# A change to a kernel

A Trainium2 kernel in raw Bass. Each change is traced through the code before it is run; then its result is given, and at the end why.

## The inputs

From the reference program:

~~~python
D_MODEL = 1024
BATCH = 1
SEQ = 256
DEPTH = 2
HEAD_DIM = 64
SWA_Q_HEADS = 8
SWA_KV_HEADS = 2
SWA_WINDOW = 128
SB_HEADS = 8
SB_Q_BLOCK = 128
MOBA_HEADS = 8
MOBA_BLOCK = 256
MOBA_TOPK = 3
MOBA_Q_CHUNK = 16
BRANCH_WIDTH = 512
N_BRANCHES = 3
D_FF = 2816
CONV_WIDTH = 3
ROPE_THETA = 10000.0
RMS_EPS = 1e-6
IN_SIZES = (
    SWA_Q_HEADS * HEAD_DIM, SWA_KV_HEADS * HEAD_DIM, SWA_KV_HEADS * HEAD_DIM,
    SB_HEADS * HEAD_DIM, SB_HEADS * HEAD_DIM, SB_HEADS * HEAD_DIM,
    MOBA_HEADS * HEAD_DIM, MOBA_HEADS * HEAD_DIM, MOBA_HEADS * HEAD_DIM,
    N_BRANCHES * D_MODEL,
)
D_IN = sum(IN_SIZES)
CHUNK = 64
Q_BLOCK = 128
ROPE_BASE = 10000.0
LN_EPS = 1e-5
NEG = -1e30
RET_HEADS = 4
RET_DIM = 64
RET_W = RET_HEADS * RET_DIM
MLA_HEADS = 8
MLA_NOPE = 64
MLA_ROPE = 32
MLA_V = 64
MLA_Q_RANK = 256
MLA_KV_RANK = 128
MLA_W = MLA_HEADS * MLA_V
MLSTM_HEADS = 4
MLSTM_DIM = 64
MLSTM_W = MLSTM_HEADS * MLSTM_DIM
MLSTM_CONV = 4
MIX_W = RET_W + MLA_W + MLSTM_W
TOP_K = 2
def setup_inputs(seed=0):
    out = dict(first_inputs(seed))
    for name, value in second_inputs(seed + 1).items():
        if name != "x":
            out[name + "_2"] = value
    return out
def setup_inputs(seed=0):
    import zlib
    import numpy as np
    out = dict(_drawn_inputs(seed))
    spreads = {}
    factors = {'norm_mix': 2.988,
     'sinks': 4.243,
     'conv_b': 4.336,
     'ret_gn_w_2': 27.938,
     'mla_q_norm_w_2': 8.0,
     'mla_kv_norm_w_2': 8.0,
     'mlstm_conv_b_2': 7.128,
     'mlstm_b_i_2': 24.879,
     'mlstm_gn_w_2': 32.802,
     'ln1_w_2': 3.454,
     'ln1_b_2': 3.196,
     'ln2_w_2': 3.613,
     'ln2_b_2': 3.276}
    for name, (base, spread) in spreads.items():
        noise = np.random.default_rng([zlib.crc32(name.encode()), seed]).standard_normal(out[name].shape)
        drawn = base * np.exp(spread * noise) if base else spread * noise
        out[name] = jnp.asarray(drawn.astype(out[name].dtype))
    for name, factor in factors.items():
        out[name] = (out[name] * factor).astype(out[name].dtype)
    return out
~~~

## The kernel

This version passes the check below. Parts that the changes do not touch are left out, as marked.

~~~python
import itertools
from contextlib import ExitStack, contextmanager
import numpy as np
import concourse.bass as bass
from concourse import mybir
F32 = mybir.dt.float32
F32R = mybir.dt.float32r
I32 = mybir.dt.int32
ALU = mybir.AluOpType
ACT = mybir.ActivationFunctionType
AX = mybir.AxisListType
P = 128
S = 256
TT = S // P
D = 1024
KT = D // P
DEPTH = 2
# ... lines 18 to 20 left out
N_EXP = 8
CH = 2048
RAW = 6
AHEAD = 3
NEG = -1e30
# ... lines 26 to 31 stand in the diff
                 "x_turned": 1, "y_free": 1}
FREE_AT_START.update({f"bank_free{i}": 1 for i in range(8)})
class Waits:
# ... lines 35 to 43 left out
    def next(self, sem, n=1):
        return self._count(sem.name, n, FREE_AT_START.get(sem.name, 0))
    def reuse(self, sem):
        return self._count("reuse " + sem.name, 1, 0)
    def all_free(self, sem):
        return self._count("reuse " + sem.name, 0, FREE_AT_START[sem.name])
    def skip(self, sem, n):
        self._count(sem.name, n, 0)
    def product_done(self, behind=0):
# ... lines 53 to 55 left out
        before, turns, chunk, rings = dict(self.passed), dict(self.turns), self.chunk, self.rings
# ... lines 57 to 82 left out
    at, out = 0, {}
# ... lines 84 to 87 left out
SHARED_TABLES = [("ident", P), ("rot64", P), ("cos64", S), ("sin64", S)]
A_TABLES, A_COLS = table_columns(SHARED_TABLES + [
    ("band", S), ("causal", S), ("before01", 3 * P), ("before", 3 * P), ("tri", P), ("ones", P)])
B_TABLES, B_COLS = table_columns(SHARED_TABLES + [
# ... lines 92 to 97 left out
COUNT = 12
UNITS = 12
# ... lines 100 to 102 left out
class Memory:
    def __init__(self, nc, ctx):
        def sb(name, shape, dt=F32):
            return ctx.enter_context(nc.sbuf_tensor(name, shape, dt))
        def sem(name):
            return ctx.enter_context(nc.semaphore(name))
# ... lines 109 to 117 left out
        self.nat = sb("nat", [P, TT, D])
        self.arena = sb("arena", [P, 7680])
# ... lines 120 to 123 left out
        self.small = sb("small", [P, 256])
        self.units = sb("units", [P, COUNT + 1], I32)
        self.places = sb("places", [P, 2 * TT], I32)
        self.token_rows = nc.dram_tensor("token_rows", (UNITS * P, D), F32, kind="Internal").ap()
        self.unit_rows = nc.dram_tensor("unit_rows", (UNITS * P, D), F32, kind="Internal").ap()
        self.zeros = sb("zeros", [P, P], F32R)
        self.bank = [ctx.enter_context(nc.psum_tensor(f"bank{i}", [P, 512], F32))[:] for i in range(8)]
# ... lines 131 to 134 left out
        self.to_act = [sem(f"to_act{i}") for i in range(8)]
        self.to_dve = [sem(f"to_dve{i}") for i in range(8)]
        self.free = [sem(f"bank_free{i}") for i in range(8)]
# ... lines 138 to 144 left out
        self.rows2_loaded = sem("rows2_loaded")
# ... lines 146 to 148 left out
        self.rstd_in = sem("rstd_in")
        self.rstd = sem("rstd")
# ... lines 151 to 184 left out
        self.picks_ready = sem("picks_ready")
        self.x_here = sem("x_here")
        self.result_ready = sem("result_ready")
        self.h_rows = sem("h_rows")
        self.y_rows = sem("y_rows")
        self.blank = sem("blank")
        self.blanked = sem("blanked")
        self.places_ready = sem("places_ready")
        self.scattered = sem("scattered")
        self.x_rows = sem("x_rows")
# ... lines 195 to 200 stand in the diff
        self.logw_ready = sem("logw_ready")
        self.gate_in = sem("gate_in")
        self.gate_out = sem("gate_out")
# ... lines 204 to 212 left out
    def tab(self, tables, name, a=0, b=None):
        lo, hi = tables[name]
        return self.tables[:, lo + a:hi if b is None else lo + b]
class Engine:
    def __init__(self, nc, mem, engine, isa, before=None):
        self.nc, self.m, self.eng, self.isa = nc, mem, engine, isa
        self.w = before.w if before else Waits(engine)
class Tensor(Engine):
    def __init__(self, nc, mem, engine, isa, before=None):
# ... lines 222 to 224 left out
    def bank(self, b):
        if b in self.known:
            self.known.remove(b)
        else:
            self.eng.wait_ge(self.m.free[b], self.w.reuse(self.m.free[b]))
        return self.m.bank[b]
    def chunk(self):
        slot, _, number = self.w.take()
# ... lines 233 to 262 left out
        bank, zeros = self.bank(b), self.m.zeros[:]
# ... lines 264 to 266 left out
    def used(self, last):
        last.then_inc(self.m.w_used, 1)
    def stay_warm(self, n=WARM):
        bank, zeros = self.bank(0), self.m.zeros[:]
        for _ in range(n):
# ... lines 272 to 274 left out
        bank, zeros = self.bank(0), self.m.zeros[:]
        for _ in range(WARM):
# ... lines 277 to 280 left out
        for half in range(2):
# ... lines 282 to 296 left out
        bank = self.bank(b)
# ... lines 298 to 301 left out
    def turn_rows(self, src, banks, ident, tiles=KT):
# ... lines 303 to 312 left out
        bank = self.bank(b)
        last = self.isa.matmul(bank[:, 0:n * S], rot, src, start=True, stop=True)
        last.then_inc(m.to_dve[b], 1)
    def scores(self, b, parts):
        bank = self.bank(b)
        for at, q0, n in ((0, 0, P), (P, P, S)):
# ... lines 319 to 325 left out
        bank = self.bank(b)
# ... lines 327 to 388 left out
class Scalar(Engine):
    def settle(self):
        self.eng.drain()
    def split(self, n=1):
        m = self.m
        for _ in range(n):
            slot, loads, _ = self.w.take()
            self.eng.wait_ge(m.raw_full[slot], loads * 16)
            self.isa.copy(m.w_hi[:, slot, :], m.raw[:, slot, :]).then_inc(m.hi_ready, 1)
    def squares(self, halves=(0, 1)):
        m = self.m
        for half in halves:
# ... lines 401 to 423 left out
    def exp_pair(self, pair, sinks):
        m = self.m
        first = 4 * (pair % 2)
# ... lines 427 to 457 left out
class Vector(Engine):
    def settle(self):
        self.eng.drain()
    def split(self, n=1):
        m = self.m
        for _ in range(n):
            slot, _, number = self.w.take()
            self.eng.wait_ge(m.hi_ready, number + 1)
            self.isa.tensor_tensor(m.w_lo[:, slot, :], m.raw[:, slot, :], m.w_hi[:, slot, :].bitcast(F32),
                                   ALU.subtract).then_inc(m.lo_ready, 1)
    def low_half(self, half, banks, hi, lo, scales=None):
# ... lines 469 to 506 left out
    def maxima(self, h, mask, first, banks=4):
# ... lines 508 to 517 left out
        last.then_inc(m.free[b], 1)
    def subtrahends(self, pair, mask, scale, sink=None, banks=4):
        m = self.m
        self.scale = scale
        first = 4 * (pair % 2)
# ... lines 523 to 533 left out
    def divided(self, pair, sink=None):
        m = self.m
        first = 4 * (pair % 2)
# ... lines 537 to 565 left out
    def oT_low(self, pair, tile0, out=(6, 7)):
# ... lines 567 to 569 left out
        self.isa.tensor_tensor(m.oT_lo[:, tile0 + pair, :], m.bank[b][:, 0:S],
                               m.oT_hi[:, tile0 + pair, :].bitcast(F32), ALU.subtract).then_inc(m.free[b], 1)
class Pool(Engine):
# ... lines 573 to 581 stand in the diff
                self.isa.indirect_dma_start(m.token_rows, bass.IndirectOffsetOnAxis(m.places[:, i:i + 1], 0),
                                            m.x[:, t, :], None).then_inc(m.scattered, 16)
        self.eng.wait_ge(m.scattered, w.next(m.scattered, 16 * 2 * TT))
        with w.repeat(units, POOL_UNIT) as u:
            self.eng.wait_ge(m.x_turned, w.reuse(m.x_turned))
            self.eng.dma_start(x_rows(m), m.token_rows[bass.ds(u * P + P, P)]).then_inc(m.x_rows, 16)
            self.eng.wait_ge(m.y_rows, w.next(m.y_rows))
# ... lines 589 to 598 stand in the diff
        n = a[1] - a[0]
        self.eng.wait_ge(m.rstd_in, self.w.next(m.rstd_in))
        self.isa.tensor_tensor(m.small[:, b:b + n], m.small[:, a[0]:a[1]], m.small[:, HALF:HALF + n], ALU.pow) \
            .then_inc(m.rstd, 1)
# ... lines 603 to 624 left out
class TensorA(Tensor):
    def layer(self, layer):
        m, w = self.m, self.w
        ident, rot = m.tab(A_TABLES, "ident"), m.tab(A_TABLES, "rot64")
# ... lines 629 to 651 left out
        for part, _ in enumerate(self.unit(4, 0)):
            if part == 3:
                self.eng.wait_ge(m.oT_ready, w.next(m.oT_ready))
        for part, _ in enumerate(self.unit(5, 4)):
# ... lines 656 to 661 left out
    def two_by_halves(self, banks, src, turn_banks, ident, roots=None):
# ... lines 663 to 665 left out
        for i, bank in enumerate(banks):
# ... lines 667 to 672 left out
        for i, (bank, c) in enumerate(zip(banks, chunks)):
# ... lines 674 to 679 left out
        for half in range(2):
# ... lines 681 to 705 left out
        last = self.rows([m.bank[4], m.bank[5]], c, D, hid, 2, 0, total, opened=j > 0)
# ... lines 707 to 724 left out
    def inputs(self, job):
        m, hT = self.m, (self.m.hT_hi, self.m.hT_lo)
        kind, _, b = job
# ... lines 728 to 732 left out
        bank, c = self.bank(b), self.chunk()
# ... lines 734 to 740 left out
    def stick_beside_inputs(self, rot):
# ... lines 742 to 758 left out
        def rotation(job):
            _, tile, _ = job
# ... lines 761 to 794 left out
        for half in range(2):
# ... lines 796 to 832 left out
        last = self.rows([m.bank[4], m.bank[5]], c, D, hid, 2, 0, total, opened=True)
# ... lines 834 to 882 left out
    def turned_half(self, half, banks, hi, scales=None):
# ... lines 884 to 886 left out
        for _ in range(n):
# ... lines 888 to 996 left out
def gate_rows(m, t):
    return a_tile(m, GATE_ROWS + 2 * t, 2)
# ... lines 999 to 1006 left out
class VectorA(Vector):
    def layer(self, layer):
# ... lines 1009 to 1021 left out
        first = 1 if layer == 0 else 0
# ... lines 1023 to 1072 left out
        last = self.isa.tensor_copy(m.roots(0), row)
# ... lines 1074 to 1078 left out
    def scaled_out(self, job, behind=0):
        m = self.m
        _, tile, b = job
# ... lines 1082 to 1091 left out
    def stick_beside_inputs(self, tile0, cos, sin):
        m = self.m
        neg = m.tab(A_TABLES, "before")
        def rope(job):
            _, tile, _ = job
# ... lines 1097 to 1161 left out
        at = BIASES[u // 2] * S + 512 * (u % 2)
# ... lines 1163 to 1173 left out
        half = u % 2
# ... lines 1175 to 1184 left out
    def add_half(self, half, products=None):
# ... lines 1186 to 1210 left out
    def hidden(self, p, j, ahead=0):
        m = self.m
        gate = hidden_gate(m).rearrange("p (a b) -> p a b", a=2)
        value = hidden_value(m)
        s = j % 3
        for b, dst, half in ((2 * p, gate, 0), (2 * p + 1, value, 1)):
# ... lines 1217 to 1244 left out
B_MIXER = 17
UNIT = 6 * EXP_STEPS
FIXED = DEPTH * (A_LAYER + B_MIXER) + 3 * FF_SUBS + 1
SHARED = B_TABLES["rot32"][0]
ALPHA = (2 * DEPTH) ** 0.25
LN1, LN2 = 0, 2 * D
QKV_NORM, GN, CONV4, BIAS_I, BIAS_F, B_PARAMS = 0, 3, 7, 27, 28, 29
ST, MV, VAR, RSTD8 = 96, 80, 64, 72
# ... lines 1253 to 1274 left out
class TensorB(TensorA):
    def mixer(self):
        m, w = self.m, self.w
        ident = m.tab(B_TABLES, "ident")
# ... lines 1279 to 1285 left out
        for half in range(2):
            self.used(self.rows(banks, self.chunk(), 384, hT, 4, 4 * half, KT, n=384))
        bank = self.bank(4)
# ... lines 1289 to 1309 left out
        self.used(self.rows([self.bank(1), self.bank(0)], c, D, ckv, 1, 0, 1, col=512))
# ... lines 1311 to 1318 left out
        bank = self.bank(b)
# ... lines 1320 to 1380 left out
    def states(self, ident):
# ... lines 1382 to 1421 left out
        self.used(products(acc[1], chunk, LATENT, False, which=(3,)))
# ... lines 1423 to 1425 left out
        products(acc[1], chunk, OTHERS, True, (0,)).then_inc(m.to_dve[2], 1)
        self.used(products(acc[1], chunk, OTHERS, True, (1,)))
    def key_rows(self, q, k, heads):
        m = self.m
        for h in heads:
# ... lines 1431 to 1433 left out
            self.isa.matmul(bank[:, S:S + P], kh[:, P:S], qh[:, P:S], start=False, stop=True,
                            skip_group_check=True).then_inc(m.to_dve[h], 1)
    def out_rows(self, v_of, n, to):
        m = self.m
        banks = [self.bank(6), self.bank(7)]
        for h in range(4):
# ... lines 1440 to 1443 left out
            first = mm(banks[0][:, at], pt[:, 0:P], v_of(0, h), start=True, stop=True, skip_group_check=True)
            mm(banks[1][:, at], pt[:, P:S], v_of(0, h), start=True, stop=False, skip_group_check=True)
            last = mm(banks[1][:, at], pt[:, S:S + P], v_of(1, h), start=False, stop=True, skip_group_check=True)
        first.then_inc(to[0], 1)
        last.then_inc(to[1], 1)
    def route(self):
        m, w = self.m, self.w
        logits = [self.bank(b)[:, 0:N_EXP] for b in range(TT)]
        self.used(self.rows(logits, self.chunk(), N_EXP, (m.hT_hi, m.hT_lo), KT, 0, KT, n=N_EXP))
        self.eng.wait_ge(m.selected, w.next(m.selected))
        bank = self.bank(2)
        below, ones = m.tab(B_TABLES, "below"), m.tab(B_TABLES, "ones")
# ... lines 1456 to 1460 left out
        mm(bank[:, 16:24], ones, sel[0], start=True, stop=False, skip_group_check=True)
        mm(bank[:, 16:24], ones, sel[1], start=False, stop=True, skip_group_check=True).then_inc(m.placed, 1)
    def experts(self):
# ... lines 1464 to 1486 stand in the diff
        for j, b in enumerate((6, 7)):
            bank = self.bank(b)
            for k in range(4 * j, 4 * j + 4):
                for t in range(TT):
                    last = self.isa.matmul(bank[:, (k % 4) * P:(k % 4 + 1) * P], m.x[:, t, k * P:(k + 1) * P],
                                           picks(m, t), start=t == 0, stop=t == TT - 1, skip_group_check=True)
            last.then_inc(m.to_act[b], 1)
    def turn_unit_rows(self):
# ... lines 1495 to 1497 left out
        for k in range(KT):
            last = self.isa.transpose(banks[k // 4][:, (k % 4) * P:(k % 4 + 1) * P], x_rows(m)[:, k * P:(k + 1) * P],
                                      m.tab(B_TABLES, "ident"))
            if k == 3:
                last.then_inc(m.to_act[6], 1)
        last.then_inc(m.to_act[7], 1)
    def rows_up(self, b):
        m = self.m
        bank = self.bank(b)
        for half in range(2):
            self.used(self.rows([bank], self.chunk(), 512, (m.hT_hi, m.hT_lo), 4, 4 * half, KT))
    def turn_hidden(self):
        m = self.m
        self.eng.wait_ge(m.h_rows, self.w.next(m.h_rows))
        bank = self.bank(2)
        for k in range(4):
# ... lines 1514 to 1520 stand in the diff
        if step == 0:
            for b in (4, 5):
                self.bank(b)
        for c in range(2):
            if between and c:
                between()
            chunk = self.chunk()
            hid = tuple(a[:, at + 2 * c:at + 2 * c + 2, 0:P] for a in (m.oT_hi, m.oT_lo))
            for half in range(2):
                last = self.rows([m.bank[4 + half]], chunk, D, hid, 2, 0, 2 if step == EXP_STEPS - 1 and c else 3,
# ... lines 1531 to 1543 stand in the diff
    return m.probs[:, :, :].rearrange("p a b -> p (a b)")[:, 0:D]
def route_part(m, i, n=16):
    return m.arena[:, ROUTE + 16 * i:ROUTE + 16 * i + n]
def chosen(m, t):
    return route_part(m, 0)[:, 8 * t:8 * t + 8]
class ScalarB(ScalarA):
    def mixer(self, layer):
# ... lines 1551 to 1557 left out
        for t in range(TT):
# ... lines 1559 to 1564 left out
            self.eng.drain().then_inc(m.free[6 + t], 1)
# ... lines 1566 to 1584 left out
        self.isa.activation(l, l, ACT.Exp, scale=-1.0)
        self.settle()
        self.isa.activation(l, l, ACT.Ln, bias=1.0).then_inc(m.l_ready, 1)
# ... lines 1588 to 1635 left out
        for t in range(TT):
            self.eng.wait_ge(m.to_act[6 + t], w.next(m.to_act[6 + t]))
# ... lines 1638 to 1646 left out
        for t in range(TT):
            self.isa.activation(m.nat[:, t, 768:D], m.bank[4 + t][:, S:2 * S], ACT.Sigmoid).then_inc(m.free[4 + t], 1)
# ... lines 1649 to 1652 left out
    def conv_rows_out(self, b, i):
        m = self.m
        self.eng.wait_ge(m.w_used, self.w.product_done())
        self.isa.activation(conv_rows(m, i), m.bank[b], ACT.Copy).then_inc(m.free[b], 1)
        self.eng.drain().then_inc(m.conv_raw, 1)
    def decays(self, h):
        m = self.m
        bank, e = M_BANKS[h], decays(m, h)
        self.eng.wait_ge(m.to_act[bank], self.w.next(m.to_act[bank]))
# ... lines 1662 to 1664 left out
        last.then_inc(m.free[bank], 1)
# ... lines 1666 to 1674 left out
    def hidden(self, p, ahead=0):
# ... lines 1676 to 1680 left out
        self.eng.drain().then_inc(m.free[2 * p], 1)
        self.split(1 + ahead)
        self.eng.wait_ge(m.hid, self.w.next(m.hid))
        self.isa.copy(m.oT_hi[:, 2 * p:2 * p + 2, :], hidden_value(m)).then_inc(m.hid_hi, 1)
    def experts(self):
        m, w = self.m, self.w
        self.high_turned((0, 1, 2, 3), m.hT_hi)
        self.split(1)
        self.eng.wait_ge(m.d_ready, w.next(m.d_ready))
        d = route_part(m, 10, 2)
# ... lines 1691 to 1712 stand in the diff
            self.split(4)
            self.eng.wait_ge(m.w_used, self.w.product_done(1))
            self.eng.wait_ge(m.y_free, self.w.reuse(m.y_free))
            for half in range(2):
# ... lines 1717 to 1722 stand in the diff
        self.eng.wait_ge(m.w_used, self.w.product_done())
        self.isa.activation(g_rows(m), m.bank[0], ACT.Silu).then_inc(m.silu_done, 1)
        self.eng.drain().then_inc(m.free[0], 1)
    def hidden_turned(self, at=0):
        m = self.m
        self.eng.wait_ge(m.to_act[2], self.w.next(m.to_act[2]))
        self.isa.copy(m.oT_hi[:, at:at + 4, 0:P], by_head(m.bank[2])).then_inc(m.hid_hi, 1)
    def gathered(self):
        m = self.m
        for j, b in enumerate((6, 7)):
            self.eng.wait_ge(m.to_act[b], self.w.next(m.to_act[b]))
            self.isa.copy(m.hT_hi[:, 4 * j:4 * j + 4, 0:P], by_head(m.bank[b])).then_inc(m.act_hi, 1)
def decays(m, h):
    return m.arena[:, B_EXP + (h % 2) * 512:B_EXP + (h % 2) * 512 + 384]
class VectorB(VectorA):
    def normed_start(self):
# ... lines 1739 to 1747 left out
        self.eng.wait_ge(m.rstd, self.w.next(m.rstd))
# ... lines 1749 to 1752 left out
    def mixer(self, layer):
# ... lines 1754 to 1764 left out
        self.eng.drain().then_inc(m.rstd_in, 1)
        self.split(1)
        self.eng.wait_ge(m.rstd, w.next(m.rstd))
# ... lines 1768 to 1774 left out
        for i, at, bias in ((2, GATE_I, BIAS_I), (0, GATE_F, BIAS_F)):
            last = self.isa.tensor_scalar(gate_row(m, i), m.bank[4][at:at + 4, 0:S], par[at:at + 4, bias:bias + 1], None,
                                          ALU.add)
        last.then_inc(m.free[4], 1)
# ... lines 1779 to 1904 left out
    def head_stats(self, rows):
# ... lines 1906 to 1912 left out
        mv = m.small[:, MV:MV + 16].rearrange("p (i two) -> p i two", two=2)
        self.isa.tensor_scalar(m.small[:, VAR:VAR + 8], mv[:, :, 1], 1e-5, None, ALU.add).then_inc(m.rstd_in, 1)
    def head_norm(self, rows_of, col):
        m = self.m
        self.eng.wait_ge(m.rstd, self.w.next(m.rstd))
# ... lines 1918 to 1924 left out
    def scaled_half(self, half, banks, tokens=range(TT)):
        m = self.m
        c = slice(512 * half, 512 * half + 512)
        for t in tokens:
            b = banks[t]
            self.isa.scalar_tensor_tensor(m.x[:, t, c], m.x[:, t, c], ALPHA, m.bank[b], ALU.mult, ALU.add) \
                .then_inc(m.free[b], 1)
# ... lines 1932 to 1935 left out
    def normed_by_tokens(self, at, loaded, banks):
        m, w = self.m, self.w
        halves = (slice(0, 512), slice(512, D))
        def centered(t, c):
            self.isa.scalar_tensor_tensor(m.x[:, t, c], m.x[:, t, c], m.small[:, MV + 2 * t:MV + 2 * t + 1],
                                          m.arena[:, at + c.start:at + c.stop], ALU.subtract, ALU.mult)
        def finished(t, c):
            return self.isa.scalar_tensor_tensor(m.x[:, t, c], m.x[:, t, c], m.small[:, RSTD8 + t:RSTD8 + t + 1],
                                                 m.arena[:, at + D + c.start:at + D + c.stop], ALU.mult, ALU.add)
        for t in range(TT):
            if t == 0:
                self.eng.wait_ge(m.to_dve[banks[0]], w.next(m.to_dve[banks[0]]))
# ... lines 1948 to 1953 left out
            self.isa.tensor_scalar(m.small[:, VAR + t:VAR + t + 1], m.small[:, MV + 2 * t + 1:MV + 2 * t + 2], 1e-5, None,
                                   ALU.add).then_inc(m.rstd_in, 1)
            if t == 0:
                self.eng.wait_ge(loaded, w.next(loaded, 16))
                for c in halves:
                    centered(t, c)
        self.eng.wait_ge(m.rstd, w.next(m.rstd))
        finished(0, halves[0])
        centered(1, halves[0])
        self.settle()
        self.eng.wait_ge(m.rstd, w.next(m.rstd))
        finished(1, halves[0]).then_inc(m.nat_ready, 1)
        centered(1, halves[1])
# ... lines 1967 to 1994 stand in the diff
        self.hidden(0)
        with w.repeat((FF_SUBS - 1) // 2, DVE_SWIGLU_TURN):
# ... lines 1997 to 1999 left out
        self.eng.wait_ge(m.to_dve[4], w.next(m.to_dve[4]))
        self.scaled_half(0, (4, 5))
        self.normed_by_tokens(LN2, m.rows2_loaded, (6, 7))
    def hidden(self, p, ahead=0):
# ... lines 2004 to 2012 left out
        self.isa.tensor_tensor(m.oT_lo[:, 2 * p:2 * p + 2, :], hidden_value(m), m.oT_hi[:, 2 * p:2 * p + 2, :].bitcast(F32),
                               ALU.subtract).then_inc(m.hid_ready, 1)
        self.eng.drain().then_inc(m.free[2 * p + 1], 1)
    def route(self):
# ... lines 2017 to 2021 left out
        tt, ts = self.isa.tensor_tensor, self.isa.tensor_scalar
        sel, lg, gate, place = (route_part(m, i) for i in (0, 1, 2, 3))
        best, second, tmp = (route_part(m, i) for i in (4, 5, 6))
# ... lines 2025 to 2027 left out
        after, better, greater = (a.rearrange("p (t e j) -> p t e j", t=TT, e=8) for a in eights)
        for t in range(TT):
            self.isa.tensor_copy(lg[:, 8 * t:8 * t + 8], m.bank[t][:, 0:8]).then_inc(m.free[t], 1)
        slots = m.tab(B_TABLES, "slots")
        def by_tile(a):
            return a.rearrange("p (t e) -> p t e", t=TT)
        shape = [P, TT, 8, 8]
        mine, other = (by_tile(lg).unsqueeze(a).to_broadcast(shape) for a in (3, 2))
# ... lines 2036 to 2059 left out
        tt(d, vals[:, 2:4], vals[:, 0:2], ALU.subtract).then_inc(m.d_ready, 1)
        self.eng.wait_ge(m.placed, w.next(m.placed))
        self.isa.scalar_tensor_tensor(place, m.bank[2][:, 0:16], 1.0, sel, ALU.add, ALU.mult)
        self.isa.tensor_copy(counts, m.bank[2][:, 16:24]).then_inc(m.free[2], 1)
        self.settle()
        ts(place, place, -1.0, None, ALU.add)
        self.settle()
# ... lines 2067 to 2093 stand in the diff
        tt, ts = self.isa.tensor_tensor, self.isa.tensor_scalar
        place, best, second, beyond = (route_part(m, i) for i in (3, 4, 5, 6))
        d, s, rank = route_part(m, 10, 2), route_part(m, 11, 4), route_part(m, 14, 8)
        slots = m.tab(B_TABLES, "slots")
        eights = m.arena[:, ROUTE + 256:ROUTE + 384]
        start, further, rows = eights[:, 0:8], eights[:, 8:16], eights[:, 16:32]
# ... lines 2100 to 2110 stand in the diff
        self.settle()
        tt(rows, rows, beyond, ALU.add)
        self.settle()
        tt(chosen_rows[:, 0:16], best, rows, ALU.mult)
        tt(chosen_rows[:, 16:32], second, rows, ALU.mult)
# ... lines 2116 to 2120 left out
        self.eng.wait_ge(m.e_ready, w.next(m.e_ready))
        ts(s[:, 0:2], d, 1.0, None, ALU.add)
        self.settle()
# ... lines 2124 to 2129 stand in the diff
            self.eng.wait_ge(m.act_hi, self.w.next(m.act_hi))
            self.isa.tensor_tensor(m.hT_lo[:, 4 * j:4 * j + 4, 0:P], by_head(m.bank[b]),
                                   m.hT_hi[:, 4 * j:4 * j + 4, 0:P].bitcast(F32), ALU.subtract).then_inc(m.free[b], 1)
        self.eng.drain().then_inc(m.x_here, 1)
    def hidden_rows(self):
        m = self.m
        self.settle()
        self.eng.wait_ge(m.silu_done, self.w.next(m.silu_done))
        self.eng.wait_ge(m.w_used, self.w.product_done())
        self.isa.tensor_tensor(h_rows(m), g_rows(m), m.bank[1], ALU.mult).then_inc(m.h_rows, 1)
        self.eng.drain().then_inc(m.free[1], 1)
    def hidden_turned(self, at=0):
        m = self.m
        self.eng.wait_ge(m.hid_hi, self.w.next(m.hid_hi))
        self.isa.tensor_tensor(m.oT_lo[:, at:at + 4, 0:P], by_head(m.bank[2]), m.oT_hi[:, at:at + 4, 0:P].bitcast(F32),
                               ALU.subtract).then_inc(m.hid_ready, 1)
        self.eng.drain().then_inc(m.free[2], 1)
# ... lines 2147 to 2186 stand in the diff
ACT_SWIGLU_TURN = {"hid": 2, "chunks": 6}
DVE_SWIGLU_TURN = {"silu_done": 2, "hid_hi": 2, "chunks": 6}
PE_UNIT = {
    "reuse bank_free0": 7, "reuse bank_free1": 7, "reuse bank_free2": 7,
    "reuse bank_free4": 1, "reuse bank_free5": 1, "reuse bank_free6": 1, "reuse bank_free7": 1,
    "hid_ready": 7, "x_rows": 16, "x_here": 1, "h_rows": 7, "chunks": 42}
ACT_UNIT = {"to_act2": 7, "to_act6": 1, "to_act7": 1, "reuse h_rows": 7, "reuse y_free": 1, "chunks": 42}
DVE_UNIT = {"act_hi": 2, "silu_done": 7, "hid_hi": 7, "chunks": 42}
POOL_UNIT = {"reuse x_turned": 1, "y_rows": 1, "y_stored": 16}
def program(nc, inp, out):
    with ExitStack() as ctx:
# ... lines 2198 to 2200 left out
        def _(sp):
            w = Waits(sp)
            w.rings = 0
            sp.dma_start(m.x[:], inp["x"][0].rearrange("(t p) d -> p t d", p=P)).then_inc(m.x_loaded, 16)
            def load(chunk):
# ... lines 2206 to 2212 stand in the diff
            before = (DEPTH * A_LAYER + B_MIXER) // RAW + 1
            load(0)
            sp.dma_start(m.tables[:, 0:SHARED], inp["tables_a"][:, 0:SHARED]).then_inc(m.shared_loaded, 16)
            sp.dma_start(m.all_cols[:], inp["cols_a"]).then_inc(m.cols_loaded, 16)
            for j in range(1, RAW):
                load(j)
            with w.repeat(before - 1, {"chunks": RAW}) as i:
                for j in range(RAW):
                    load(i * RAW + (RAW + j))
            sp.wait_ge(m.blank, w.next(m.blank))
            for c in range(before * RAW, FIXED + RAW):
                load(c)
                if blanks:
# ... lines 2226 to 2237 stand in the diff
            sp.wait_ge(m.stored, w.next(m.stored, 16 * TT))
        @block.gpsimd
        def _(pool):
# ... lines 2241 to 2244 left out
            for sem in [m.hi_ready, m.lo_ready, m.w_used, m.probs_turned, m.weighed, m.h_rows, m.x_turned, m.y_free] + m.free:
# ... lines 2246 to 2264 left out
            for layer in range(DEPTH):
                e.power((CMS, CMS + 4), CRS)
                e.power((VAR, VAR + 8), RSTD8)
                e.power((VAR, VAR + 8), RSTD8)
                for at, loaded in ((LN1, m.rows_loaded), (LN2, m.rows2_loaded)):
                    pool.dma_start(m.arena[:, at:at + 2 * D], inp["norms"][layer, at:at + 2 * D].partition_broadcast(P)) \
                        .then_inc(loaded, 16)
                for t in range(TT):
                    e.power((VAR + t, VAR + t + 1), RSTD8 + t)
                if layer == 0:
                    for t in range(TT):
# ... lines 2276 to 2282 stand in the diff
            a.split(1)
            act.wait_ge(m.cols_loaded, 16)
            for layer in range(DEPTH):
# ... lines 2286 to 2293 left out
        def _(dve):
# ... lines 2295 to 2310 left out
        def _(pe):
# ... lines 2312 to 2340 left out
    before = i[:, None] < i[None, :]
# ... lines 2342 to 2344 left out
        ident=np.eye(P), rot64=rotation(DH // 2), cos64=cos, sin64=sin,
        band=np.concatenate([window, causal], 1), causal=np.concatenate([0 * one, causal], 1),
        before01=np.concatenate([before, one, before], 1),
        before=np.concatenate([np.where(before, 0.0, NEG), 0 * one, np.where(before, 0.0, NEG)], 1),
# ... lines 2349 to 2375 left out
    for half in range(2):
# ... lines 2377 to 2398 left out
    before = i[:, None] < i[None, :]
# ... lines 2400 to 2416 left out
    def add(w, k):
        out.extend(chunk_of(w[a:a + k]) for a in range(0, w.shape[0], k))
# ... lines 2419 to 2445 left out
        for half in range(2):
# ... lines 2447 to 2495 left out
~~~

## The check

Each version is built for the chip and then run in the instruction-level simulator with its race detector on. The run must end, and the outputs must be finite and agree with the reference within bounds. A version can fail by a data race, a semaphore race, a deadlock, NaN or inf, wrong values, a read of memory that it has not written, or a refusal by the build. The simulator fills memory that was never written with NaN and refuses most reads of bytes that still belong to an earlier tile.

## Change 1, to the kernel above

~~~diff
--- before.py
+++ after.py
@@ -26,6 +26,7 @@
 SCALE = DH**-0.5
 FF_SUBS = D_FF // 256
 EXP_STEPS = D_EXP // 512
+LAST_EXPERT = N_EXP - 1
 A_LAYER = 15 + 18 + 6 + 3 * FF_SUBS
 assert A_LAYER % RAW == 0
 FREE_AT_START = {"hi_ready": RAW, "lo_ready": RAW, "w_used": RAW, "probs_turned": 4, "weighed": 2, "h_rows": 1,
@@ -195,6 +196,9 @@
         self.x_turned = sem("x_turned")
         self.y_stored = sem("y_stored")
         self.y_free = sem("y_free")
+        self.y_last = sem("y_last")
+        self.picks_turned = sem("picks_turned")
+        self.shares_used = sem("shares_used")
         self.shares = [sem(f"shares{t}") for t in range(TT)]
         self.n_ready = sem("n_ready")
         self.lom_ready = sem("lom_ready")
@@ -573,9 +577,9 @@
     def experts(self):
         m, w = self.m, self.w
         self.eng.wait_ge(m.units_ready, w.next(m.units_ready))
-        units = self.isa.value_load(m.units[0:1, COUNT:COUNT + 1], min_val=8, max_val=11)
+        units = self.isa.value_load(m.units[0:1, COUNT:COUNT + 1], min_val=7, max_val=10)
         self.eng.wait_ge(m.places_ready, w.next(m.places_ready))
-        self.eng.wait_ge(m.blanked, w.next(m.blanked, 16 * (UNITS - 1 + UNITS - N_EXP)))
+        self.eng.wait_ge(m.blanked, w.next(m.blanked, 16 * (UNITS - 1 + UNITS - LAST_EXPERT)))
         for which in range(2):
             for t in range(TT):
                 i = 2 * which + t
@@ -589,10 +593,13 @@
             self.eng.dma_start(m.unit_rows[bass.ds(u * P, P)], y_rows(m)).then_inc(m.y_stored, 16)
             self.eng.wait_ge(m.y_stored, w.next(m.y_stored, 16))
             self.eng.sem_inc(m.y_free, 1)
+        self.eng.wait_ge(m.x_turned, w.reuse(m.x_turned))
         for t in range(TT):
+            if t:
+                self.eng.wait_ge(m.shares_used, w.next(m.shares_used))
             for which in range(2):
                 i = 2 * which + t
-                self.isa.indirect_dma_start(share(m, which, t), None, m.unit_rows,
+                self.isa.indirect_dma_start(share(m, which), None, m.unit_rows,
                                             bass.IndirectOffsetOnAxis(m.places[:, i:i + 1], 0)).then_inc(m.shares[t], 16)
     def power(self, a, b):
         m = self.m
@@ -1464,23 +1471,47 @@
         m, w = self.m, self.w
         self.gather()
         self.eng.wait_ge(m.units_ready, w.next(m.units_ready))
-        units = self.isa.value_load(m.units[0:1, COUNT:COUNT + 1], min_val=8, max_val=11)
+        units = self.isa.value_load(m.units[0:1, COUNT:COUNT + 1], min_val=7, max_val=10)
         self.eng.wait_ge(m.x_here, w.next(m.x_here))
         with w.repeat(units, PE_UNIT):
-            self.rows_up(0)
-            self.rows_up(1)
-            for step in range(EXP_STEPS - 2):
-                self.rows_up(0)
-                self.turn_hidden()
-                self.rows_up(1)
-                self.rows_down(step)
-            self.rows_up(0)
-            self.turn_hidden()
-            self.rows_up(1)
+            self.unit_steps()
             self.turn_unit_rows()
             self.rows_down(EXP_STEPS - 2, self.turn_hidden, m.x_turned)
             self.rows_down(EXP_STEPS - 1)
             self.eng.wait_ge(m.x_here, w.next(m.x_here))
+        self.unit_steps(self.turn_picks)
+        self.rows_down(EXP_STEPS - 2, self.turn_hidden)
+        self.rows_down(EXP_STEPS - 1, ends=(m.to_act[4], m.to_act[5]))
+        self.rows_to_tokens()
+    def unit_steps(self, first=lambda: None):
+        self.rows_up(0)
+        self.rows_up(1)
+        first()
+        for step in range(EXP_STEPS - 2):
+            self.rows_up(0)
+            self.turn_hidden()
+            self.rows_up(1)
+            self.rows_down(step)
+        self.rows_up(0)
+        self.turn_hidden()
+        self.rows_up(1)
+    def turn_picks(self):
+        m = self.m
+        self.eng.wait_ge(m.picks_ready, self.w.next(m.picks_ready))
+        bank = self.bank(3)
+        for t in range(TT):
+            last = self.isa.transpose(bank[:, t * P:(t + 1) * P], picks(m, t), m.tab(B_TABLES, "ident"))
+        last.then_inc(m.to_act[3], 1)
+    def rows_to_tokens(self):
+        m = self.m
+        self.eng.wait_ge(m.picks_turned, self.w.next(m.picks_turned))
+        for t in range(TT):
+            for half in range(2):
+                if t == 0:
+                    self.eng.wait_ge(m.y_last, self.w.next(m.y_last))
+                b = TOKEN_BANKS[2 * t + half]
+                self.isa.matmul(self.bank(b), turned_picks(m, t), y_rows(m)[:, 512 * half:512 * half + 512],
+                                start=True, stop=True).then_inc(m.to_dve[b], 1)
     def gather(self):
         m = self.m
         self.eng.wait_ge(m.picks_ready, self.w.next(m.picks_ready))
@@ -1514,7 +1545,7 @@
             last = self.isa.transpose(bank[:, k * P:(k + 1) * P], h_rows(m)[:, k * P:(k + 1) * P],
                                       m.tab(B_TABLES, "ident"))
         last.then_inc(m.to_act[2], 1)
-    def rows_down(self, step, between=None, behind=None):
+    def rows_down(self, step, between=None, behind=None, ends=None):
         m = self.m
         at = LAST_HIDDEN if step == EXP_STEPS - 1 else 0
         self.eng.wait_ge(m.hid_ready, self.w.next(m.hid_ready))
@@ -1531,13 +1562,17 @@
                                  col=512 * half, opened=step > 0 or c > 0)
                 if behind is not None and c == half == 0:
                     last.then_inc(behind, 1)
-            self.used(last)
+                if ends is not None and c:
+                    last.then_inc(ends[half], 1)
+            if ends is None or c == 0:
+                self.used(last)
 def arena_part(at, n):
     return lambda m, t=0: m.arena[:, at + t * n:at + (t + 1) * n]
-picks = arena_part(0, P)
+picks, turned_picks = arena_part(0, P), arena_part(2 * P, P)
 g_rows, h_rows = arena_part(768, 512), arena_part(1280, 512)
 ROUTE = 4 * D + 48
 LAST_HIDDEN = 4
+TOKEN_BANKS = (0, 1, 3, 6)
 def x_rows(m):
     return m.nat[:, 0, :]
 def y_rows(m):
@@ -1691,22 +1726,11 @@
         self.isa.activation(d, d, ACT.Exp).then_inc(m.e_ready, 1)
         self.gathered()
         self.eng.wait_ge(m.units_ready, w.next(m.units_ready))
-        units = self.isa.value_load(m.units[0:1, COUNT:COUNT + 1], min_val=8, max_val=11)
+        units = self.isa.value_load(m.units[0:1, COUNT:COUNT + 1], min_val=7, max_val=10)
         self.eng.preload_act_table(ACT.Silu)
         self.split(1)
         with w.repeat(units, ACT_UNIT):
-            self.split(1)
-            self.gate_rows()
-            self.split(2)
-            for _ in range(EXP_STEPS - 2):
-                self.split(2)
-                self.gate_rows()
-                self.hidden_turned()
-                self.split(4)
-            self.split(2)
-            self.gate_rows()
-            self.hidden_turned()
-            self.split(2)
+            self.unit_steps()
             self.gathered()
             self.split(1)
             self.hidden_turned(LAST_HIDDEN)
@@ -1717,6 +1741,33 @@
                 self.isa.copy(y_rows(m)[:, 512 * half:512 * half + 512], m.bank[4 + half]) \
                     .then_inc(m.free[4 + half], 1)
             self.eng.drain().then_inc(m.y_rows, 1)
+        self.unit_steps(self.picks_out)
+        self.split(1)
+        self.hidden_turned(LAST_HIDDEN)
+        self.split(1)
+        self.eng.wait_ge(m.y_free, self.w.reuse(m.y_free))
+        for half in range(2):
+            self.eng.wait_ge(m.to_act[4 + half], self.w.next(m.to_act[4 + half]))
+            self.isa.copy(y_rows(m)[:, 512 * half:512 * half + 512], m.bank[4 + half]).then_inc(m.y_last, 1)
+    def unit_steps(self, first=lambda: None):
+        self.split(1)
+        self.gate_rows()
+        self.split(2)
+        first()
+        for _ in range(EXP_STEPS - 2):
+            self.split(2)
+            self.gate_rows()
+            self.hidden_turned()
+            self.split(4)
+        self.split(2)
+        self.gate_rows()
+        self.hidden_turned()
+        self.split(2)
+    def picks_out(self):
+        m = self.m
+        self.eng.wait_ge(m.to_act[3], self.w.next(m.to_act[3]))
+        self.isa.copy(m.arena[:, 2 * P:4 * P], m.bank[3][:, 0:2 * P]).then_inc(m.free[3], 1)
+        self.eng.drain().then_inc(m.picks_turned, 1)
     def gate_rows(self):
         m = self.m
         self.eng.wait_ge(m.h_rows, self.w.reuse(m.h_rows))
@@ -1967,28 +2018,6 @@
         finished(0, halves[1])
         self.settle()
         finished(1, halves[1]).then_inc(m.nat_ready, 1)
-    def row_stats(self, half):
-        m = self.m
-        for t in range(TT):
-            i = ST + 12 * t + 6 * half
-            self.isa.bn_stats(m.small[:, i:i + 6], m.x[:, t, 512 * half:512 * half + 512])
-    def layer_norm(self, at, ready):
-        m = self.m
-        self.settle()
-        for t in range(TT):
-            self.isa.bn_aggr(m.small[:, MV + 2 * t:MV + 2 * t + 2], m.small[:, ST + 12 * t:ST + 12 * t + 12])
-        self.settle()
-        mv = m.small[:, MV:MV + 4].rearrange("p (i two) -> p i two", two=2)
-        self.isa.tensor_scalar(m.small[:, VAR:VAR + 2], mv[:, :, 1], 1e-5, None, ALU.add).then_inc(m.rstd_in, 1)
-        self.eng.wait_ge(m.rstd, self.w.next(m.rstd))
-        self.eng.wait_ge(m.rows2_loaded, self.w.next(m.rows2_loaded, 16))
-        for t in range(TT):
-            x = m.x[:, t, :]
-            self.isa.scalar_tensor_tensor(x, x, m.small[:, MV + 2 * t:MV + 2 * t + 1], m.arena[:, at:at + D],
-                                          ALU.subtract, ALU.mult)
-            self.settle()
-            self.isa.scalar_tensor_tensor(x, x, m.small[:, RSTD8 + t:RSTD8 + t + 1], m.arena[:, at + D:at + 2 * D],
-                                          ALU.mult, ALU.add).then_inc(ready, 1)
     def feed_forward(self):
         m, w = self.m, self.w
         self.low_turned((0, 1, 2, 3), m.hT_hi, m.hT_lo)
@@ -2067,27 +2096,28 @@
         for t in range(TT):
             self.isa.tensor_scalar(picks(m, t), slots, place[:, 8 * t:8 * t + 1], None, ALU.is_equal)
         self.eng.drain().then_inc(m.picks_ready, 1)
-        full, rank = (route_part(m, i, 8) for i in (13, 14))
+        full, rank, from_last = (route_part(m, i, 8) for i in (13, 14, 15))
         ts(full, counts, float(P), None, ALU.is_gt)
-        self.isa.tensor_copy(m.units[:, 0:8], slots[:, 0:8])
-        self.isa.tensor_scalar(m.units[:, 11:12], slots[:, 0:1], 0.0, None, ALU.mult)
+        self.isa.tensor_copy(m.units[:, 0:LAST_EXPERT], slots[:, 0:LAST_EXPERT])
+        self.isa.tensor_scalar(m.units[:, 10:12], slots[:, 0:2], 0.0, float(LAST_EXPERT), ALU.mult, ALU.add)
         self.settle()
         one = m.tab(B_TABLES, "ones")[:, 0:8]
         self.isa.tensor_tensor_scan(rank, one, full, 0.0, ALU.mult, ALU.add)
         self.settle()
-        ts(m.units[:, COUNT:COUNT + 1], rank[:, 7:8], 8.0, None, ALU.add)
+        ts(m.units[:, COUNT:COUNT + 1], rank[:, 7:8], float(LAST_EXPERT), None, ALU.add)
+        ts(from_last, slots[:, 0:8], -float(LAST_EXPERT), None, ALU.add)
         shape = [P, 3, 8]
         mine = eights[1][:, 0:24].rearrange("p (k e) -> p k e", k=3)
         tt(mine, rank.unsqueeze(1).to_broadcast(shape), slots[:, 1:4].unsqueeze(2).to_broadcast(shape), ALU.is_equal)
         self.settle()
         tt(mine, mine, full.unsqueeze(1).to_broadcast(shape), ALU.mult)
         self.settle()
-        tt(mine, mine, slots[:, 0:8].unsqueeze(1).to_broadcast(shape), ALU.mult)
+        tt(mine, mine, from_last.unsqueeze(1).to_broadcast(shape), ALU.mult)
         self.settle()
         rests = eights[2][:, 0:3]
         self.isa.tensor_reduce(rests, mine, AX.X, ALU.add)
         self.settle()
-        self.isa.tensor_copy(m.units[:, 8:11], rests)
+        ts(m.units[:, LAST_EXPERT:LAST_EXPERT + 3], rests, float(LAST_EXPERT), None, ALU.add)
         self.eng.drain().then_inc(m.units_ready, 1)
     def rows_of_tokens(self):
         m, w = self.m, self.w
@@ -2100,11 +2130,12 @@
         chosen_rows, at = eights[:, 32:64], eights[:, 64:68]
         def by_tile(a):
             return a.rearrange("p (t e) -> p t e", t=TT)
-        self.isa.scalar_tensor_tensor(further, rank, 6.0, slots[:, 0:8], ALU.add, ALU.subtract)
-        ts(start, slots[:, 0:8], float(P), None, ALU.mult)
+        ts(start[:, 0:LAST_EXPERT], slots[:, 0:LAST_EXPERT], float(P), None, ALU.mult)
+        ts(start[:, LAST_EXPERT:8], rank[:, 7:8], float(LAST_EXPERT), float(P), ALU.add, ALU.mult)
+        ts(further, rank, LAST_EXPERT - 2.0, float(P), ALU.add, ALU.mult)
         ts(beyond, place, P - 0.5, None, ALU.is_gt)
         self.settle()
-        ts(further, further, float(P), None, ALU.mult)
+        tt(further, further, start, ALU.subtract)
         tt(by_tile(rows), by_tile(place), start.unsqueeze(1).to_broadcast([P, TT, 8]), ALU.add)
         self.settle()
         tt(by_tile(beyond), by_tile(beyond), further.unsqueeze(1).to_broadcast([P, TT, 8]), ALU.mult)
@@ -2124,6 +2155,12 @@
         self.isa.reciprocal(s[:, 0:2], s[:, 0:2])
         self.settle()
         tt(s[:, 2:4], s[:, 0:2], d, ALU.mult)
+        self.settle()
+        share7 = route_part(m, 9, 4)
+        tt(share7[:, 0:2], s[:, 0:2], by_tile(best)[:, :, LAST_EXPERT], ALU.mult)
+        tt(share7[:, 2:4], s[:, 2:4], by_tile(second)[:, :, LAST_EXPERT], ALU.mult)
+        self.settle()
+        tt(share7[:, 0:2], share7[:, 0:2], share7[:, 2:4], ALU.add)
     def gathered(self):
         m = self.m
         for j, b in enumerate((6, 7)):
@@ -2147,40 +2184,92 @@
     def experts(self):
         m, w = self.m, self.w
         self.eng.wait_ge(m.units_ready, w.next(m.units_ready))
-        units = self.isa.value_load(m.units[0:1, COUNT:COUNT + 1], min_val=8, max_val=11)
+        units = self.isa.value_load(m.units[0:1, COUNT:COUNT + 1], min_val=7, max_val=10)
         self.gathered()
         self.rows_of_tokens()
         with w.repeat(units, DVE_UNIT):
+            self.unit_steps()
+            self.gathered()
+            self.hidden_turned(LAST_HIDDEN)
             self.split(4)
-            self.hidden_rows()
-            for _ in range(EXP_STEPS - 2):
-                self.split(2)
-                self.hidden_turned()
-                self.split(2)
-                self.hidden_rows()
-                self.split(2)
+        place = route_part(m, 3)
+        for t in range(TT):
+            e = 8 * t + LAST_EXPERT
+            self.isa.tensor_scalar(picks(m, t), m.tab(B_TABLES, "slots"), place[:, e:e + 1], None, ALU.is_equal)
+        self.eng.drain().then_inc(m.picks_ready, 1)
+        self.unit_steps(self.scaled_rows, self.shares_in(0, 0), self.shares_in(0, 1), lambda: None,
+                        self.shares_in(1, 0), self.shares_in(1, 1))
+        self.hidden_turned(LAST_HIDDEN)
+        self.split(1)
+        self.result()
+    def unit_steps(self, *beside):
+        self.split(4)
+        self.hidden_rows()
+        for step in range(EXP_STEPS - 2):
             self.split(2)
             self.hidden_turned()
             self.split(2)
             self.hidden_rows()
-            self.gathered()
-            self.hidden_turned(LAST_HIDDEN)
-            self.split(4)
+            if beside:
+                beside[step]()
+            self.split(2)
+        self.split(2)
+        self.hidden_turned()
+        self.split(2)
+        self.hidden_rows()
+        if beside:
+            beside[EXP_STEPS - 2]()
+    def scaled_rows(self):
+        m = self.m
         for t in range(TT):
             self.isa.tensor_scalar(m.x[:, t, :], m.x[:, t, :], ALPHA, None, ALU.mult)
-        for t in range(TT):
+    def shares_in(self, t, which):
+        m = self.m
+        gate = route_part(m, 11, 4)[:, 2 * which + t:2 * which + t + 1]
+        def add():
             self.settle()
-            self.eng.wait_ge(m.shares[t], w.next(m.shares[t], 32))
-            for which in range(2):
-                i = 2 * which + t
-                gate = route_part(m, 11, 4)[:, i:i + 1]
-                self.isa.scalar_tensor_tensor(m.x[:, t, :], share(m, which, t), gate, m.x[:, t, :], ALU.mult, ALU.add)
-                self.settle()
-        for half in range(2):
-            self.row_stats(half)
-        self.layer_norm(LN2, m.result_ready)
-def share(m, which, t):
-    return m.nat[:, t, :] if which == 0 else m.arena[:, t * D:(t + 1) * D]
+            if which == 0:
+                self.eng.wait_ge(m.shares[t], self.w.next(m.shares[t], 32))
+            last = self.isa.scalar_tensor_tensor(m.x[:, t, :], share(m, which), gate, m.x[:, t, :], ALU.mult, ALU.add)
+            if which:
+                last.then_inc(m.shares_used, 1)
+        return add
+    def result(self):
+        m, w = self.m, self.w
+        share7 = route_part(m, 9, 4)
+        def var_of(t):
+            for half in range(2):
+                b = TOKEN_BANKS[2 * t + half]
+                x = m.x[:, t, 512 * half:512 * half + 512]
+                self.eng.wait_ge(m.to_dve[b], w.next(m.to_dve[b]))
+                self.isa.scalar_tensor_tensor(x, m.bank[b], share7[:, t:t + 1], x, ALU.mult, ALU.add)
+            self.settle()
+            for half in range(2):
+                i = ST + 12 * t + 6 * half
+                self.isa.bn_stats(m.small[:, i:i + 6], m.x[:, t, 512 * half:512 * half + 512])
+            self.settle()
+            self.isa.bn_aggr(m.small[:, MV + 2 * t:MV + 2 * t + 2], m.small[:, ST + 12 * t:ST + 12 * t + 12])
+            self.settle()
+            self.isa.tensor_scalar(m.small[:, VAR + t:VAR + t + 1], m.small[:, MV + 2 * t + 1:MV + 2 * t + 2], 1e-5, None,
+                                   ALU.add).then_inc(m.rstd_in, 1)
+        def centered(t):
+            self.isa.scalar_tensor_tensor(m.x[:, t, :], m.x[:, t, :], m.small[:, MV + 2 * t:MV + 2 * t + 1],
+                                          m.arena[:, LN2:LN2 + D], ALU.subtract, ALU.mult)
+        def finished(t):
+            self.settle()
+            self.eng.wait_ge(m.rstd, w.next(m.rstd))
+            self.isa.scalar_tensor_tensor(m.x[:, t, :], m.x[:, t, :], m.small[:, RSTD8 + t:RSTD8 + t + 1],
+                                          m.arena[:, LN2 + D:LN2 + 2 * D], ALU.mult, ALU.add).then_inc(m.result_ready, 1)
+        self.settle()
+        self.eng.wait_ge(m.rows2_loaded, w.next(m.rows2_loaded, 16))
+        var_of(0)
+        centered(0)
+        var_of(1)
+        finished(0)
+        centered(1)
+        finished(1)
+def share(m, which):
+    return m.nat[:, which, :]
 PE_FFN_TURN = {
     "reuse bank_free0": 1, "reuse bank_free1": 1, "reuse bank_free2": 1, "reuse bank_free3": 1,
     "hid_ready": 2, "chunks": 6}
@@ -2206,7 +2295,7 @@
                 raw, _, number = w.take()
                 sp.wait_ge(m.w_used, number + 1)
                 sp.dma_start(m.raw[:, raw, :], inp["weights"][chunk]).then_inc(m.raw_full[raw], 16)
-            blanks = [(m.token_rows, u) for u in range(1, UNITS)] + [(m.unit_rows, u) for u in range(N_EXP, UNITS)]
+            blanks = [(m.token_rows, u) for u in range(1, UNITS)] + [(m.unit_rows, u) for u in range(LAST_EXPERT, UNITS)]
             def blank(rows, unit):
                 sp.dma_start(rows[unit * P:(unit + 1) * P].rearrange("p (n c) -> p n c", n=4),
                              m.all_cols[:, BLANK].unsqueeze(1).to_broadcast([P, 4, D // 4])).then_inc(m.blanked, 16)
@@ -2226,12 +2315,14 @@
                     blank(*blanks.pop(0))
             assert not blanks
             sp.wait_ge(m.units_ready, w.next(m.units_ready))
-            units = sp.value_load(m.units[0:1, COUNT:COUNT + 1], min_val=8, max_val=11)
+            units = sp.value_load(m.units[0:1, COUNT:COUNT + 1], min_val=7, max_val=10)
             with w.repeat(units, {"chunks": UNIT}) as u:
                 for at, first, end in ((0, RAW, UNIT), (1, 0, RAW)):
                     expert = sp.value_load(m.units[0:1, bass.ds(u + at, 1)], min_val=0, max_val=N_EXP - 1)
                     for j in range(first, end):
                         load(expert * UNIT + (FIXED + j))
+            for j in range(RAW, UNIT):
+                load(LAST_EXPERT * UNIT + FIXED + j)
             for t in range(TT):
                 sp.wait_ge(m.result_ready, w.next(m.result_ready))
                 sp.dma_start(out[0, t * P:(t + 1) * P], m.x[:, t, :]).then_inc(m.stored, 16)
@@ -2276,7 +2367,8 @@
                         e.power((VAR + t, VAR + t + 1), RSTD8 + t)
                 else:
                     e.experts()
-                    e.power((VAR, VAR + 2), RSTD8)
+                    for t in range(TT):
+                        e.power((VAR + t, VAR + t + 1), RSTD8 + t)
         @block.scalar
         def _(act):
             a = ScalarA(nc, m, act, nc.scalar)
~~~

### Trace

1. The diff, hunk by hunk.
 - `LAST_EXPERT = 7`; three new semaphores `y_last`, `picks_turned`, `shares_used`, none in `FREE_AT_START`.
 - Pool: trip range 7..10, blank count `16 * (11 + 5)`, one more `x_turned` reuse, `share(m, which)` in `nat`, a `shares_used` wait before t=1.
 - Tensor: loop body through `unit_steps`, then a last unit outside the loop with `turn_picks` (bank 3), `ends` on banks 4 and 5, `rows_to_tokens` (banks 0, 1, 3, 6).
 - Scalar: the same split, `picks_out` to arena columns 256..511, `y_last` increments.
 - Vector: unit table rebuilt around expert 7 last, row offsets, `share7`, second picks, shares beside the unit, `result`.
 - Sync: blanks from unit 7, the tail load of expert 7.
 - Pool power: two single-column calls.

2. Unit table. With no full expert: `rank[7]`=0, count 7, units[0:7]=0..6, units[10:12] = 7, units[7:10] = rests+7 = 7. The trip u=6 in sync reads units[7] = 7 for the first RAW chunks, then the tail loads `range(RAW, UNIT)` of 7. With expert 2 full: `from_last`[2] = -5, rests[0] = -5, units[7] = 2, units[8] = 7, count 8. With expert 7 full: `from_last`=0, so its rest slot holds 7, and count is 8. Its overflow then runs as the loop's unit 7, and its first 128 rows as the last unit. Both are right. Three full experts give count 10 and units[10] = 7. `tensor_scalar(..., 0.0, 7.0, mult, add)` writes columns 10 and 11, disjoint from 7..9 and 0..6.

3. Row offsets. `start` for e<7 is 128e; for 7 it is (rank7+7)*128, one past the loop's units. `further` = (rank+5)*128 - start. For expert 2 with rank 1: 768-256 = 512; a place 130 goes to 256+130+512 = 898 = 7*128+2, unit 7. Correct. For 7 full with rank 1: start = 8*128, further = 768-1024 = -256; place 130 gives 1024+130-256 = 898, unit 7 as well. Rows of `token_rows` are offset by P through `u * P + P` in `x_rows`. The old scatter used one index for scatter and gather, with token_rows at u*P+P, so unit 0 reads rows 128..; how `m.places` holds the offsets stands in left-out lines 2116 to 2120. The scatter indexes `m.token_rows` with the same `places` as the gather from `unit_rows`.

4. Does that make the loop off by one? In the old code trip u turns `x_rows` of unit u+1 while unit u runs, and unit 0 comes from `gather` with picks. So token row u*P+P is the next unit's rows, and unit_rows[u*P] is unit u's result. Trip count-1 loads unit `count` = rank7+7, expert 7's first rows, for the last unit. Consistent. Units up to index 10 occur, within 12.

5. Blanked memory. `blanks` has 11 + 5 = 16 entries; the wait is 16*(11+12-7) = 256. Sync pops blanks in the loop `range(before * RAW, FIXED + RAW)`, then asserts empty. before = (2*A_LAYER+17)//6+1; FF_SUBS = 11, A_LAYER = 72, (144+17)//6+1 = 27, so before*RAW = 162. FIXED+RAW = 2*(72+17)+33+1+6 = 218, giving 56 trips, enough for 16. Expert 7's slots in `unit_rows` are at unit rank7+7 and no longer written by a store; the gather of such a row reads blanked zeros. Blanked from 7 up covers it. `places` for tokens among expert 7's first 128 rows then contribute zero through the share, and `share7` adds the product.

6. Does the gather read the other rows after stores? Pool waits each `y_stored` inside the loop, then `x_turned` reuse.
 - `nat[:,0]` is `x_rows`; Tensor's `turn_unit_rows` reads it and `x_turned` fires on the first down matmul after it, per trip. Pool's reuse inside trip u waits for earlier turns; the extra reuse after the loop waits for the last one. FREE_AT_START "x_turned": 1 makes the first trip's wait free: values 1..count with initial 1, and after the loop count+1, all increments.
 - `nat[:,1]` is plausibly `y_rows`. The old share used `nat[:, t, :]` and arena for both, after the final store.

7. So does the gather into `nat[:,1]` collide with `y_rows` of the last unit? The line after `def y_rows(m):` is `return m.probs[:, :, :].rearrange("p a b -> p (a b)")[:, 0:D]`. That body follows 1531..1543, and the diff context ends at `def y_rows(m):`, so the printed return belongs to it. y_rows is in `probs`, disjoint from `nat`. Closed.

8. Arena: `picks` 0..255, `turned_picks` 256..511, g_rows 768..1279, h_rows 1280..1791. LN2 = 2048 to 4096; ROUTE = 4144. LN1's 0..2047 is overlaid after the layer's norm. Old share(1,·) took 0..2047, now unused. `rows2_loaded` of layer 1 lands at 2048..4095, untouched. `route_part(m, 9, 4)` is ROUTE+144..148; part 10 is `d`, part 11 `s`, 13 to 15 used in route; `eights` begin ROUTE+256 in `rows_of_tokens`. Part 15 = 240..247 ends at 248. Part 9 has no other use in the printed lines.

9. Second picks. Vector rewrites `picks` after the loop; the first picks' reader is `gather`, whose matmuls were followed by bank 6/7 consumption before the loop. `place` (part 3) is intact: `rows_of_tokens` reads it. Tensor's `picks_ready` waits: gather takes 1, `turn_picks` 2. The increment is on a drain. Bank 3 through `reuse(free[3])`; Tensor transposes fp32 to fp32, at 256 columns, in one bank. Order: Tensor issues rows_up(0), rows_up(1), then `turn_picks`; Vector issues the picks before its split(4). Scalar `picks_out` comes after split(1), gate_rows, split(2). Tensor needs chunks for both rows_up = 4: Scalar presplits 1 before the loop, then 1+2 = 4. Good, then `to_act[3]`, no cycle.

10. Transposed picks: picks[token, slot] as rhs for gather; now turned[slot, token] as lhsT times y_rows[slot, 512] gives token rows. Both fp32, one bank each. `bank(b)` waits on 0, 1, 3, 6. Bank 6's last read is Vector's gathered of the last trip, freed. Bank 3 freed by the copy. The t==0 `y_last` waits are next 1 and 2, one per half; the second copy covers all. `y_last` increments come from Scalar in order.

11. Chunk counts in the last unit. UNIT = 42 = 7*6 with EXP_STEPS 7. Scalar in-loop: unit_steps = 1+2+5*(2+4)+2+2 = 37, then split(1), and (hidden) split(4) = 42. The last: 37+1+1 = 39, plus the 1+2... The presplits number: gathered path shows split(1), split(1) before the loop (high_turned then preload), so 2 ahead at least plus line-level context; needed total at the end is exact consumption. The loop carries the same lead in: Tensor per unit uses 42, Scalar 42; Scalar lead of 3 (router chunk, AHEAD) ends at 0 after 39. Vector: split(4)+5*(2+2+2)+2+2 = 38, +4 = 42; the last is 38+1 = 39. Lead 3 matches `AHEAD = 3`. Step 9's presplit count therefore only grows.

12. `rows_down` with `ends`: c=1 half 0 and half 1 increment to_act[4], to_act[5] instead of `used`. The last chunk's w_used is not sent. Are there later waits on it? Sync loads 36 in the tail and the final chunk needs the earlier ones; the missing increment has no later load. The second matmul cannot take both increments, which is why `used` is dropped. In `turn_hidden` between, `self.bank(2)` and hidden order are as in the loop.

13. oT hazards: `hidden_turned(LAST_HIDDEN)` writes tiles 4..7 as in the loop. Scalar's copy to `y_rows` waits `y_free` reuse: FREE 1, Pool increments per trip after the store completes. In the last unit it is count+1, met after the final store. Pool gives `y_free` before `x_turned`; no cycle. The loop's waits keep `product_done(1)`; the last uses to_act[4], to_act[5]. Does bank 4 get read while Tensor writes bank 5? Different banks.

14. Shares beside. `beside` list: steps 0..4 get scaled_rows, (0,0), (0,1), noop, (1,0); index EXP_STEPS-2 = 5 gets (1,1). Six entries, good. `scaled_rows` rewrites `m.x` in place: its readers include Tensor's `gather` and Pool's scatter; Pool waited `scattered` before the loop, and its stores gate Scalar's y chain, but Vector's proof is via x_rows and x turns of the loop. (0,0) settles, waits 32 of shares[0]; (0,1) settles and increments `shares_used`; Pool waits it before regathering `nat`. `nat[:,0]` was read by (0,0) earlier and drained at (0,1)'s settle. Both readers closed.

15. Does waiting deadlock? Shares need the last trip's y stored, which needs Scalar's loop-end copies, independent of Vector's last unit. Closed. Pool's `power` follows `experts`; Vector's rstd_in comes later. `var_of(1)` writes VAR+1, `finished(0)` waits rstd.

16. `result`: `centered(0)` after `var_of(0)` reads MV, settled before VAR. `var_of(1)` has settles. `finished(0)` settles then waits. `centered(1)`, settle in `finished(1)`. RSTD8 read after `rstd`. rstd is incremented per power; could the second power fire before the first wait? Same Pool engine in order, only count grows. HALF `n`=1 fine. bank 0/1/3/6 reads by `to_dve` values counted through `next`. For `to_dve` increments in Tensor: banks 0, 1, 3, 6 each +1. Fine.

17. Forecast. The riskiest access is the gather into `nat[:, 0]` behind Tensor's turns, closed by `self.eng.wait_ge(m.x_turned, w.reuse(m.x_turned))`. `m.nat[:, 1]` and `y_rows` are closed too. The chunk lead and left-out `places` lines remain unseen. The forecast is a pass.

Verdict before the run: it passes the check (chance of passing: 77 in 100).

### Result

The version deadlocked.

~~~text
DeadlockException: Deadlock detected!
simulate(): machine quiescent with 10 timeline(s) still parked — deadlock:
  The program has branches, so an instruction said to be still to come may never run.
  Core 0: ACT is stuck at I-2978 (TensorCopy, kernel.py:401): raw_full2 (Sem102) is 1456 and must be >= 1472. Everything found on this core that adds to it has run; SP I-855 (DMACopy, kernel.py:2297) is the last in program order.
  Core 0: PE is stuck at I-16342 (RegisterAlu, just before kernel.py:1513): y_last (Sem193) is 0 and must be >= 1. ACT I-2983 (TensorCopy, kernel.py:1751) would add 1, but comes 3 instructions after I-2978, where ACT is stuck; 1 more instruction would add to it.
  Core 0: PL is stuck at I-1066 (TensorTensor, kernel.py:608): rstd_in (Sem144) is 17 and must be >= 18. DVE I-6504 (TensorScalarPtr, kernel.py:2253) would add 1, but comes 8 instructions after I-6495, where DVE is stuck; 1 more instruction would add to it.
  Core 0: DVE is stuck at I-6495 (TensorScalarPtr, kernel.py:2245): to_dve0 (Sem117) is 34 and must be >= 35. PE I-16344 (Matmult, kernel.py:1513) would add 1, but comes 1 instruction after I-16342, where PE is stuck.
  Core 0: SP
~~~

## Trying a fix

ACT waits in `split` for `raw_full2` at 1472, a 92nd load of slot 2; it stands at 1456, 91 loads, and SP has no more. FIXED is 2*(72+17)+33+1 = 212. Seven trips and the last unit make 212+8*42 = 548 chunks, so slot 2 gets 91. The loop's `product_done(1)` follows 42 more splits and must cover the unit's 42nd product, which with AHEAD = 3 likely means a Scalar lead of 4. The last unit may then split 38, but `unit_steps` takes 37 and two added `split(1)` calls make 39. The second asks for chunk 549. PE's `y_last`, DVE's `to_dve0` and PL's `rstd_in` waits follow from it; SP's line is cut. A repair must drop one split; the one after `hidden_turned(LAST_HIDDEN)` is surplus. Vector's 39 fit its lead of 3.

~~~diff
--- before.py
+++ after.py
@@ -1745,5 +1745,4 @@
         self.split(1)
         self.hidden_turned(LAST_HIDDEN)
-        self.split(1)
         self.eng.wait_ge(m.y_free, self.w.reuse(m.y_free))
         for half in range(2):
~~~

Scalar now takes 4+38 = 42 chunks for the last unit, the number SP loads, and goes on to both `y_last` copies. Vector already passed its own last split, so its count stays. What first runs now includes `rows_to_tokens`, the normalization in `result` and the two single-column powers. A wrong `to_dve` count for bank 3 or 6, or wrong values, could still have been hidden, but the printed lines show neither. Chance of passing: 88 in 100.

The patched version passed the check.

The run confirms that one Scalar split was surplus; the patched version was not run on a chip. The patch cures the fault: `split` takes only what sync loads, and no wait is added and no overlap given up. The lead of 4 was a guess at the left-out body of `product_done`, and so was Vector's lead of 3; the run bears both out. The printed lines show no other place to mend.

## Why change 1 failed

The deciding rule is arithmetic from the code: a wait for more than all increments together is never met. A chip would hang too; the Trainium skill's page on debugging hangs lists unsatisfiable semaphore waits as a cause. Before the change the last unit was an ordinary loop trip: each engine took as many chunks per trip as sync loaded, and sync's loads ran `RAW` ahead of the trips, so a Scalar lead smaller than that was always covered.

The trace in hindsight. Step 11 went wrong. It counted Scalar's 39 correctly, then fitted the lead to it: "Lead 3 matches `AHEAD = 3`". `AHEAD` was never shown to be Scalar's lead, and one figure was used for two engines.

The printed waits separate them. Scalar's `gate_rows` calls `product_done()` after lead+1 splits and needs the first 2 chunks of the unit used. Vector's `hidden_rows` makes the same call after lead+4 splits and needs 4. With the same distance subtracted, Scalar's lead is one greater than Vector's, so the two engines could not both end on 39. If the distance is `AHEAD`, 4+1-3 = 2 and 3+4-3 = 4. The body of `product_done` is left out, so this is an inference, which the total of loads and the patched version's run bear out.

Step 9 erred likewise by entering the unit with one presplit chunk, though the true, larger lead only strengthens its finding of no cycle there. Step 12 checked sync's last load only against `w_used`, not against Scalar's takes. Step 3 was wrong that unit 0 reads rows 128 onward of `token_rows`: Pool's trip 0 loads those rows for unit 1, and unit 0 comes from `gather`, as step 4 then found; the failure does not turn on it.

To carry over. When the last trip of a software-pipelined loop is peeled off, recount each engine's takes separately as one trip's count minus that engine's own lead, and compare the total with the loads issued.
